# A change to a kernel

A Trainium2 kernel in raw Bass. Each change is traced through the code before it is run; then its result is given, and at the end why.

## The inputs

From the reference program:

~~~python
D_MODEL = 1024
BATCH = 1
SEQ = 512
DEPTH = 2
GRID_W = 64
CTX_LEN = 256
D_MIX = D_MODEL
BRANCH_W = D_MIX // 2
A_HEADS = 8
A_QK = BRANCH_W // (2 * A_HEADS)
A_V = 2 * A_QK
CONV_W = 3
C_HEADS = 8
C_HEAD_DIM = BRANCH_W // C_HEADS
NA_KH = 8
NA_KW = 16
D_GROUPS = 8
D_GROUP_W = BRANCH_W // D_GROUPS
Q_BLOCK = 128
ROPE_BASE = 10000.0
EPS = 1e-6
N_EVEN = (DEPTH + 1) // 2
N_ODD = DEPTH // 2
EVEN_IN = 8 * BRANCH_W
ODD_IN = 6 * BRANCH_W
DEPTH_2 = 1
SSD_HEADS = 8
SSD_HEAD_DIM = 64
SSD_D = SSD_HEADS * SSD_HEAD_DIM
SSD_GROUPS = 2
SSD_STATE = 128
SSD_CONV = 4
SSD_CHUNK = 128
SSD_CONV_DIM = SSD_D + 2 * SSD_GROUPS * SSD_STATE
SSD_COLS = SSD_D + SSD_CONV_DIM + SSD_HEADS
RWKV_HEADS = 8
RWKV_HEAD_DIM = 64
RWKV_D = RWKV_HEADS * RWKV_HEAD_DIM
DECAY_LORA = 64
AAA_LORA = 64
GATE_LORA = 128
RWKV_COLS = 3 * RWKV_D + DECAY_LORA + AAA_LORA + GATE_LORA
RWKV_GN_EPS = 64e-5
D_MIX_2 = SSD_D + RWKV_D
D_IN = SSD_COLS + RWKV_COLS
D_FF = 2816
FFN_CONV = 3
NORM_EPS = 1e-6
def setup_inputs(seed=0):
    out = dict(first_inputs(seed))
    for name, value in second_inputs(seed + 1).items():
        if name != "x":
            out[name + "_2"] = value
    return out
def setup_inputs(seed=0):
    import zlib
    import numpy as np
    out = dict(_drawn_inputs(seed))
    spreads = {}
    factors = {'lam_a': 8.0,
     'rpb_c': 6.343,
     'ssd_conv_b_2': 3.525,
     'ssd_d_2': 3.027,
     'rwkv_w2_2': 8.0,
     'rwkv_a0_2': 4.118,
     'rwkv_k_k_2': 3.667,
     'rwkv_k_a_2': 2.803,
     'rwkv_ln_w_2': 3.634,
     'rwkv_ln_b_2': 8.0,
     'ffn_conv_b_2': 3.793}
    for name, (base, spread) in spreads.items():
        noise = np.random.default_rng([zlib.crc32(name.encode()), seed]).standard_normal(out[name].shape)
        drawn = base * np.exp(spread * noise) if base else spread * noise
        out[name] = __import__('jax').numpy.asarray(drawn.astype(out[name].dtype))
    for name, factor in factors.items():
        out[name] = (out[name] * factor).astype(out[name].dtype)
    return out
~~~

## The kernel

This version passes the check below. Parts that the changes do not touch are left out, as marked.

~~~python
import math
from contextlib import ExitStack
import concourse.bass as bass
import numpy as np
from concourse import mybir
F32 = mybir.dt.float32
F32R = mybir.dt.float32r
ALU = mybir.AluOpType
ACT = mybir.ActivationFunctionType
AX = mybir.AxisListType
P = 128
D = 1024
KD = D // P
S = 512
L = 256
TX = S // P
TC = L // P
NT = TX + TC
ST = S + L
BW = 512
FT = BW // P
EPS = 1e-6
BANK = 512
A_HEADS = 8
A_QK = 32
# ... lines 26 to 40 left out
SSD_HEADS = 8
# ... lines 42 to 46 left out
FF_T = D_FF // P
class Steps:
    def __init__(self, eng, sem, base=0):
        self.eng, self.sem, self.base, self.n = eng, sem, base, 0
    def inc(self, instruction):
        self.n += 1
        instruction.then_inc(self.sem, 1)
        return self.n
    def link(self, instruction):
        self.inc(instruction)
        self.eng.wait_ge(self.sem, self.base + self.n)
# ... lines 58 to 77 left out
def bank(env, b, width=BANK, at=0):
    return env.PS[:, b * BANK + at : b * BANK + at + width]
CW = 256
# ... lines 81 to 83 left out
        self.env, self.prefix, self.offset = env, prefix, offset
# ... lines 85 to 88 left out
class Ring:
    def __init__(self, env, name, source, chunks, parts, ahead=False):
        self.env, self.nc, self.source, self.chunks, self.parts = env, env.nc, source, chunks, parts
        self.hi_done, self.lo_done = env.semaphore(name + "_weights_hi"), env.semaphore(name + "_weights_lo")
# ... lines 93 to 117 left out
    def hi(self, act, i, s, freed=None):
        act.wait_ge(self.env.raw_in[s], self.base[s] + 16 + 16 * i)
        if freed is not None:
            act.wait_ge(*freed)
        self.nc.scalar.copy(self.slot(2 * i + s, s)[:, 0], self.env.raw[s][:]).then_inc(self.hi_done, 1)
    def lo(self, eng, c, s, on=None):
        eng.wait_ge(self.hi_done, c + 1)
        parts = self.slot(c, s)
        (on or self.nc.gpsimd).tensor_tensor(parts[:, 1], self.env.raw[s][:], parts[:, 0].bitcast(F32), ALU.subtract).then_inc(
            self.lo_done, 1)
# ... lines 128 to 133 left out
    def transposed(self, s, f, out, tokens, cols=P):
# ... lines 135 to 137 left out
    def transposed_step(self, s, f, out, tokens, k, cols=P):
# ... lines 139 to 145 left out
        env = self.env
# ... lines 147 to 157 left out
def weight_halves(env, name, offsets, order=(0, 1)):
    wide = [env.at(f"{name}_half{i}", [P, 2, KD, BANK], F32R, offset) for i, offset in enumerate(offsets)]
    return wide, [wide[order[c // 2]][:, :, :, c % 2 * CW : (c % 2 + 1) * CW] for c in range(D // CW)]
def split_hi(env, mix, g, t, tok=None):
    tok = env.tok if tok is None else tok
    return env.nc.scalar.copy(tok[:, 0, g * FT : (g + 1) * FT, t * P : (t + 1) * P], mix[g][:, :, t * P : (t + 1) * P])
def split_lo(env, eng, mix, g, t, tok=None):
    tok = env.tok if tok is None else tok
    cols = slice(t * P, (t + 1) * P)
    hi = tok[:, 0, g * FT : (g + 1) * FT, cols].bitcast(F32)
    return eng.tensor_tensor(tok[:, 1, g * FT : (g + 1) * FT, cols], mix[g][:, :, cols], hi, ALU.subtract)
def stage_out(env, name, streams, mix, ring, wide, next_ring, lead, home_free, junk, first_side=0, split_tiles=1, begun=0):
    nc = env.nc
    jobs = [(x, t, t0 + t, gate, gain, shift) for x, n, t0, gate, gain, shift in streams for t in range(n)]
# ... lines 172 to 174 left out
    lead_chunks, lead_tokens = lead
    sem = lambda n: env.semaphore(f"{name}_{n}")
    mix_hi, mix_lo, product, squared, based, root_ready, gated, added = (
        sem("mix_hi"), sem("mix_lo"), sem("product"), sem("squared"), sem("based"), sem("root"), sem("gated"), sem("added"))
    resquared, reroot, inverse, scaled, turned, affine_done, hi_done, lo_done, step = (
        sem("resquared"), sem("reroot"), sem("inverse"), sem("scaled"), sem("turned"), sem("affine"), sem("hi_done"), sem("lo_done"),
        sem("step"))
    ss = junk[:, D + 2 * P : D + 2 * P + 4 * tiles].rearrange("p (t x) -> p t x", x=4)
    y, diag = junk[:, 0:D], [junk[:, D + j * P : D + (j + 1) * P] for j in range(2)]
    out = lambda i, h=0, n=2: env.PS[:, (2 * (i % 2) + h) * BANK : (2 * (i % 2) + h + n) * BANK]
    back = lambda i: env.PS[:, (4 + 2 * (i % 2)) * BANK : (6 + 2 * (i % 2)) * BANK].rearrange("p (k t) -> p k t", t=P)
# ... lines 186 to 192 stand in the diff
    with nc.Block() as block:
        @block.sync
        def _(sp):
            for s in range(2):
                sp.wait_ge(ring.lo_done, ring.chunks - 1 + s)
# ... lines 198 to 204 stand in the diff
        def _(act):
            def split(i):
                for g in range(groups(i)):
                    split_hi(env, mix, g, jobs[i][2]).then_inc(mix_hi, 1)
            def square(i, h):
                if done[i, h] > 1:
                    act.wait_ge(squared, done[i, h] - 1)
                act.wait_ge(product, done[i, h])
                nc.scalar.activation(
                    y[:, h * BANK : (h + 1) * BANK], out(i, side(i, h), 1), ACT.Square, scale=D**-0.5, accum_out=ss[:, i, h : h + 1]).then_inc(squared, 1)
            def root(i):
                act.wait_ge(squared, done[i, 1])
                act.wait_ge(based, i + 1)
                nc.scalar.activation(ss[:, i, 1:2], ss[:, i, 1:2], ACT.Sqrt, bias=ss[:, i, 0:1]).then_inc(root_ready, 1)
            def norm(i):
                x, t = jobs[i][0:2]
                act.wait_ge(added, i + 1)
                nc.scalar.activation(y, x[:, t, :], ACT.Square, scale=D**-0.5, accum_out=ss[:, i, 2:3]).then_inc(resquared, 1)
                act.wait_ge(resquared, i + 1)
                nc.scalar.activation(ss[:, i, 2:3], ss[:, i, 2:3], ACT.Sqrt, bias=env.eps[:]).then_inc(reroot, 1)
# ... lines 225 to 227 left out
                nc.scalar.activation(diag[i % 2], env.ident[:], ACT.Copy, scale=ss[:, i, 2:3]).then_inc(scaled, 1)
            def hi(i):
                act.wait_ge(affine_done, i + 1)
# ... lines 231 to 239 stand in the diff
                if i == tiles - 2:
                    for s in range(2):
# ... lines 242 to 256 left out
        def _(pe):
            def multiply(i, h, turned_tile=None):
                for c in (half_chunk(i, h), half_chunk(i, h) + 1):
                    pe.wait_ge(ring.lo_done, c + 1)
                if i >= split_tiles:
                    pe.wait_ge(mix_lo, splits(i + 1))
                if h == 0 and i >= 2:
# ... lines 264 to 270 stand in the diff
                    for n, (wp, tp) in enumerate(PASSES):
                        m = nc.tensor.matmul(
                            out(i, side(i, h), 1), env.tok[:, tp, k, cols(i)], wide[side(i, h)][:, wp, k, :], start=step_k == 0 and n == 0, stop=step_k == KD - 1 and n == 2)
# ... lines 274 to 284 left out
            for n in range(2 * lead_chunks):
                c, f = n // 2, n % 2
                if f == 0:
                    pe.wait_ge(next_ring.lo_done, c + 1)
                pe.wait_ge(added, tiles - 1 + c)
                pe.wait_ge(lo_done, lead_tokens // P)
# ... lines 291 to 297 stand in the diff
                            bank(env, n, lead_tokens), next_ring.parts[c][:, wp, k, f * P : (f + 1) * P], env.tok[:, tp, k, 0:lead_tokens],
                            start=k == 0 and i == 0, stop=k == KD - 1 and i == 2)
        @block.vector
        def _(dve):
            st = Steps(dve, step)
            def split(i):
                for g in range(groups(i)):
                    dve.wait_ge(mix_hi, splits(i) + g + 1)
                    split_lo(env, nc.vector, mix, g, jobs[i][2]).then_inc(mix_lo, 1)
            def residual(i):
                x, t, _at, gate = jobs[i][0:4]
                r = ss[:, i, 1:2]
                dve.wait_ge(squared, done[i, 0])
                nc.vector.tensor_scalar(ss[:, i, 0:1], ss[:, i, 0:1], EPS, None, ALU.add).then_inc(based, 1)
                dve.wait_ge(root_ready, i + 1)
                st.link(nc.vector.reciprocal(r, r))
                nc.vector.scalar_tensor_tensor(out(i), out(i), r, gate, ALU.mult, ALU.mult).then_inc(gated, 1)
                dve.wait_ge(gated, i + 1)
                nc.vector.tensor_tensor(x[:, t, :], out(i), x[:, t, :], ALU.add).then_inc(added, 1)
            def invert(i):
                q = ss[:, i, 2:3]
                dve.wait_ge(reroot, i + 1)
                nc.vector.reciprocal(q, q).then_inc(inverse, 1)
            def affine(i):
# ... lines 322 to 324 left out
                if shift is not None:
                    st.link(m)
                    m = nc.vector.tensor_tensor(back(i), back(i), wide_column(shift), ALU.add)
                m.then_inc(affine_done, 1)
            def lo(i):
# ... lines 330 to 338 stand in the diff
                residual(i)
                invert(i)
                residual(i + 1)
                affine(i)
                if i < tiles - 2:
                    lo(i)
                invert(i + 1)
                affine(i + 1)
                if i == tiles - 2:
                    lo(i)
                lo(i + 1)
E_Z, E_G, E_O, E_Q, E_K = range(5)
EVEN_EARLY, EVEN_LATE, EVEN_BEGUN = 8, 6, 2
MOD_FIRST, MOD_LATE, MW = 8, 16, CW // 4
def mod_product(env, b, cond, slot, at=0):
# ... lines 354 to 382 left out
def stage_even_mixer(env, ring, out_ring, wide, pT, vN, taps, homes, mix):
    nc, A = env.nc, env.A
    EARLY, TILES = 2 * EVEN_EARLY, 2 * (EVEN_EARLY + EVEN_LATE)
    GROUP = P // A_QK
# ... lines 387 to 391 left out
    with ExitStack() as ctx:
        sem = lambda n: env.semaphore("even_" + n)
        sb = lambda n, shape: ctx.enter_context(nc.sbuf_tensor("mixer_" + n, shape, F32))
        front = Region(env, "front", homes["turned"])
        cond, npre = front("cond", [P, KD, 32]), front("npre", [P, 2, KD, 2])
        lam, lam_t, lam_s, ss = front("lam", [P, 4, A_QK]), front("lam_t", [P, A_QK]), front("lam_s", [P, 2]), front("ss", [P, NT])
# ... lines 398 to 422 left out
        OT = pT[:, E_O * FT : (E_O + 1) * FT, :]
# ... lines 424 to 432 left out
        lam_dot, lam_exp, step = sem("lam_dot"), sem("lam_exp"), sem("step")
        squares, mean_ready, root_ready, inverse_ready, scaled, scaled_c, turned_in, raw_even, raw_odd = (
# ... lines 435 to 441 left out
        tile_ready, x_out, c_copied, c_multiplied, silu_done, v_ready, v_out = (
            sem("tile_ready"), sem("x_out"), sem("c_copied"), sem("c_multiplied"), sem("silu_done"), sem("v_ready"), sem("v_out"))
        x_ready, c_ready = sem("x_ready"), sem("c_ready")
        stacked, scores_ready = env.even_stacked, [sem(f"scores{m}") for m in range(2)]
        max_ready, exp_done, combined, turned = [sem(f"max{m}") for m in range(2)], [sem(f"exp{m}") for m in range(2)], sem("combined"), sem("turned")
        turned_out, pv_ready, o_out, unit_step = sem("turned_out"), sem("pv"), sem("o_out"), sem("unit_step")
# ... lines 448 to 454 stand in the diff
        jobs = [(s, k) for k in range(KD) for s in streams]
        x_bank = lambda n: bank(env, 6 if n >= EARLY else (6, 5)[n % 2])
        c_bank = lambda n: bank(env, 7 if n >= EARLY else (7, 4)[n % 2], L)
        v_bank = lambda n: bank(env, 6 + n % 2, CW)
        vjobs = [(s, t) for s in range(2) for t in range(NT)]
# ... lines 460 to 470 left out
        chunk = lambda n: n // 2 + (2 if n >= EARLY else 0)
        X_WORK, C_WORK = 6 * KD, 3 * KD
        issued = lambda work: 2 * LED - 1 + work * 2 // 17
        x_after = lambda n: (issued((n - EARLY) * (X_WORK + C_WORK) + X_WORK) - 1) // 2
        c_after = lambda n: (issued((n - EARLY + 1) * (X_WORK + C_WORK)) - 1) // 2
# ... lines 476 to 479 left out
        def x_made(eng, n):
            eng.wait_ge(*((tile_ready, n + 1) if n < EARLY else (x_ready, n - EARLY + 1)))
        def c_made(eng, n):
            eng.wait_ge(*((tile_ready, n + 1) if n < EARLY else (c_ready, n - EARLY + 1)))
# ... lines 484 to 486 left out
        with nc.Block() as block:
            @block.sync
            def _(sp):
                def weights(c):
                    sp.dma_start(env.raw[c % 2][:], A["w_in_even"][c]).then_inc(env.raw_in[c % 2], 16)
                def head(h):
                    if h >= 2:
                        sp.wait_ge(scores_ready[1], NT * (h - 1))
                    if h == GROUP:
                        sp.wait_ge(head_lo_done, 8)
                    lo = [head_lo[j][:, h // GROUP :: 2, :] for j in range(2)]
                    load_even_head(sp, h, [[head_hi[j][:] for j in range(2)], lo], stack, stacked)
                sp.dma_start(cond[:], A["cond"]).then_inc(cond_in, 16)
                sp.dma_start(env.X[:], A["x"].rearrange("(t p) d -> p t d", p=P)).then_inc(x_in, 16)
# ... lines 501 to 548 left out
            def _(pool):
                def lo(j):
                    k = jobs[j][1]
                    pool.wait_ge(hi_done, j + 1)
                    pool.wait_ge(normed_c_odd if k % 2 else normed_c_even, k // 2 + 1)
                    nc.gpsimd.tensor_tensor(job_part(j, 1), job_norm(j), job_part(j, 0).bitcast(F32), ALU.subtract).then_inc(lo_c, 1)
# ... lines 555 to 568 left out
            def _(pe):
# ... lines 570 to 754 left out
                for n in range(2, EARLY):
# ... lines 756 to 760 left out
                    pe.wait_ge(x_out, n - 1)
# ... lines 762 to 765 left out
                    ring.transposed(s, f, (x_bank(n), c_bank(n)), ((0, S), (S, ST))).then_inc(tile_ready, 1)
# ... lines 767 to 769 left out
                for n, (s, t) in enumerate(vjobs):
                    if t == 0:
                        pe.wait_ge(ring.lo_done, EVEN_EARLY + s + 1)
                    if n == 0:
                        pe.wait_ge(x_out, EARLY - 1)
                    elif n == 1:
                        pe.wait_ge(c_multiplied, products(EARLY - 1))
# ... lines 777 to 785 stand in the diff
                    if n == V_LED:
                        pe.wait_ge(late_affine, 2)
                        pe.wait_ge(x_out, EARLY)
                        pe.wait_ge(c_multiplied, products(EARLY))
# ... lines 790 to 793 left out
                for n in range(EARLY, TILES):
# ... lines 795 to 797 left out
                    if n == EARLY:
                        pe.wait_ge(v_out, len(vjobs) - 1)
                    else:
                        pe.wait_ge(x_out, n)
                    for c, out, tokens, ready in ((0, x_bank(n), slice(0, S), x_ready), (1, c_bank(n), slice(S, ST), c_ready)):
                        if c and n == EARLY:
# ... lines 804 to 833 left out
            def _(act):
# ... lines 835 to 840 left out
                act.dma_start(env.subln[:], A["subln"]).then_inc(small_in, 16)
# ... lines 842 to 938 left out
                for n in range(EARLY):
                    if not product(n):
                        copied(n)
                    if n == 3 * FT - 1:
                        act.wait_ge(x_out, n + 1)
# ... lines 944 to 958 left out
                for u in range(LED, UNITS + 2):
# ... lines 960 to 967 left out
                    for n in range(EARLY, TILES):
                        if u == c_after(n):
                            if not product(n):
                                copied(n)
                            if n % 2 and chunk(n) + 2 < ring.chunks:
                                c = chunk(n) + 2
                                ring.hi(act, c // 2, c % 2, (c_ready, n - EARLY + 1))
                        if u == c_after(n) + 1 and product(n):
                            f = n % FT
                            act.wait_ge(c_multiplied, products(n + 1))
                            act.wait_ge(x_out, n + 1)
# ... lines 979 to 986 left out
                out_ring.hi(act, 0, 0)
                act.wait_ge(o_mean, 1)
                nc.scalar.activation(root[:], env.PS[:, T0 : T0 + P], ACT.Sqrt).then_inc(o_root, 1)
                out_ring.hi(act, 0, 1)
                act.wait_ge(x_ready, TILES - EARLY)
                for t in range(EVEN_BEGUN):
                    split_hi(env, mix, 1, t, env.out_tok).then_inc(mixed_hi, 1)
                for n, a in ((TILES - 2, 0), (TILES - 1, FT - 1)):
                    if a:
                        copied(n)
# ... lines 997 to 1002 stand in the diff
                def added(n, b):
                    keep = [*range(8, 12), *range(20, 24)]
                    out = gate_rows[:, keep.index(n) * MW : (keep.index(n) + 1) * MW] if n in keep else mod_row[:, n * MW : (n + 1) * MW]
                    return nc.vector.tensor_tensor(out, bank(env, b, MW), bmod[:, n * MW : (n + 1) * MW], ALU.add)
                def affines(l, b, done):
                    cols = bank(env, b, 4 * MOD_FIRST).rearrange("p (j k r) -> p j k r", j=2, k=KD)
                    nc.vector.scalar_tensor_tensor(env.gain[:, l], cols[:, 1], 1.0, npre[:, l], ALU.add, ALU.mult).then_inc(done, 1)
                    nc.vector.tensor_copy(env.shift[:, l], cols[:, 0]).then_inc(done, 1)
# ... lines 1011 to 1013 left out
                def affine_part(n):
                    cols = bank(env, 2 + n % 2, 4).rearrange("p (k r) -> p k r", r=2)
                    tiles = slice(2 * n % KD, 2 * n % KD + 2)
                    dve.wait_ge(cols_ready, n + 1)
                    if n < MOD_FIRST // 2:
                        m = nc.vector.tensor_copy(env.shift[:, 0, tiles], cols)
                    else:
                        m = nc.vector.scalar_tensor_tensor(env.gain[:, 0, tiles], cols, 1.0, npre[:, 0, tiles], ALU.add, ALU.mult)
# ... lines 1022 to 1029 left out
                def lo(j):
                    dve.wait_ge(hi_done, j + 1)
                    dve.wait_ge(normed_x, jobs[j][1] + 1)
                    nc.vector.tensor_tensor(job_part(j, 1), job_norm(j), job_part(j, 0).bitcast(F32), ALU.subtract).then_inc(lo_x, 1)
# ... lines 1034 to 1042 left out
                dve.wait_ge(step, st.n)
                dve.wait_ge(squares, NT // 2)
                nc.vector.tensor_scalar(ss[:], ss[:], 1.0 / D, EPS, ALU.mult, ALU.add).then_inc(mean_ready, 1)
# ... lines 1046 to 1052 left out
                nc.vector.reciprocal(ss[:], ss[:]).then_inc(inverse_ready, 1)
                dve.wait_ge(inverse_ready, 1)
                for x, t, at in each[:TX]:
                    nc.vector.tensor_scalar(xs[:, at, :], x[:, t, :], ss[:, at : at + 1], None, ALU.mult).then_inc(scaled, 1)
# ... lines 1057 to 1139 left out
                def maximum(u, m):
                    _, _, n, _ = unit(u)
                    dve.wait_ge(scores_ready[m], u + 1)
                    nc.vector.tensor_reduce(neg_max[:, m : m + 1], score(m, n), AX.X, ALU.max, negate=True).then_inc(max_ready[m], 1)
# ... lines 1144 to 1154 left out
                def gate_row(i):
# ... lines 1156 to 1159 left out
                    nc.vector.tensor_tensor(env.gate[g], rows, env.gate[source], ALU.mult).then_inc(rows_read, 1)
# ... lines 1161 to 1167 left out
                for n in range(EARLY):
# ... lines 1169 to 1175 left out
                    if n >= EARLY - 2:
                        for i in (2 * (n - EARLY + 2), 2 * (n - EARLY + 2) + 1):
                            head_rest(i, 0)
                for n, (s, t) in enumerate(vjobs):
                    if n == 2:
# ... lines 1181 to 1187 stand in the diff
                        unit_steps(n - V_LED)
                for u in range(LED, UNITS + 1):
                    unit_steps(u)
                    if u - 1 in SPLITS:
                        head_rest(SPLITS.index(u - 1), 1)
                    for n in range(EARLY, TILES):
# ... lines 1194 to 1200 left out
                def normed_head(f):
                    dve.wait_ge(spread_ready, f + 1)
                    for j, (a, b) in enumerate(((0, S), (S, ST))):
                        m = nc.vector.tensor_tensor(OT[:, f, a:b], bank(env, spread_banks[f] + j, b - a), OT[:, f, a:b], ALU.mult)
                    m.then_inc(o_normed, 1)
                def gate_head(f):
# ... lines 1207 to 1213 stand in the diff
                dve.wait_ge(pv_ready, PAIRS)
                nc.vector.memset(head_mean[:], 0.0).then_inc(mean_made, 1)
# ... lines 1216 to 1221 left out
                x_evacuated(TILES - 1)
                for f in range(FT):
                    normed_head(f)
                for f in range(FT - 1):
                    gate_head(f)
# ... lines 1227 to 1232 stand in the diff
        sb = lambda scope, name, shape: scope.enter_context(nc.sbuf_tensor("even_" + name, shape, F32))
        pT_at = nc.sbuf_base
        group = 4 * FT * ST
        pT, vN = sb(layer, "pT", [P, 5 * FT, ST]), sb(layer, "v", [P, NT, BW])
        ring = Ring(env, "even", A["w_in_even"], 8 * BW // CW, env.operands("even", ST), ahead=True)
# ... lines 1238 to 1242 left out
        wide, chunks = weight_halves(env, "out0", (env.parts_at, pT_at + E_Q * group), (1, 0))
        out_ring = Ring(env, "out0", A["w_out"][0], D // CW, chunks, ahead=True)
        env.out_tok = env.at("out0_token_parts", [P, 2, KD, ST], F32R, env.tok_at)
        mix = [pT[:, g * FT : (g + 1) * FT, :] for g in (E_G, E_Z)]
        stage_even_mixer(env, ring, out_ring, wide, pT, vN, taps, homes, mix)
        env.tok = env.out_tok
        env.ring = Ring(env, "odd", A["w_in_odd"], sum(ODD_CHUNKS) + 4, env.chunk_parts("odd"), ahead=True)
# ... lines 1250 to 1256 stand in the diff
def stage_odd_proj(env, ring, pT, kT, vN, uN, tables, v_kept):
    nc = env.nc
    ONLY_X, KEYS = ODD_CHUNKS
    with ExitStack() as ctx:
        sem = lambda name: env.semaphore("odd_" + name)
        tile_ready, x_out, c_out, n_ready, n_out = sem("tile_ready"), sem("x_out"), sem("c_out"), sem("natural_ready"), sem("natural_out")
        tables_in, kept_in, grouped_in = sem("tables_in"), sem("kept_in"), sem("grouped_in")
        x_bank, c_bank = lambda j: bank(env, j % 4), lambda j: bank(env, 4 + j, L)
        jobs = [(ONLY_X + KEYS + s, vN, t) for s in range(2) for t in range(NT)]
        jobs += [(ONLY_X + KEYS + 2 + s, uN, t) for s in range(2) for t in range(TX)]
        with nc.Block() as block:
            @block.sync
            def _(sp):
                ring.load_rest(sp)
                sp.wait_ge(n_out, 2 * NT)
# ... lines 1272 to 1277 left out
                for first, tile, n in ((0, 0, TX), (NA_GROUP * ROWS, NT, NA_SEAMS)):
                    rows = v_kept[first : first + n * P].rearrange("(t p) d -> p t d", p=P)
                    sp.dma_start(vN[:, tile : tile + n, :], rows).then_inc(grouped_in, 16)
                sp.wait_ge(n_ready, 2 * NT + TX)
# ... lines 1282 to 1287 left out
                ring.all_lo(pool, 1)
            @block.tensor
            def _(pe):
# ... lines 1291 to 1302 stand in the diff
                            pe.wait_ge(ring.lo_done, 2 * i + j // 2 + 1)
                        pe.wait_ge(x_out, 4 * i + j - 3)
                        ring.transposed(j // 2, j % 2, (x_bank(j),), ((0, S),)).then_inc(tile_ready, 1)
                for j in range(2 * KEYS):
                    n = 2 * ONLY_X + j
                    tile(j // 2, j % 2, n, n - 3, (x_bank(j), c_bank(j)), ((0, S), (S, ST)))
                for n, (c, _, t) in enumerate(jobs):
                    if t == 0:
                        pe.wait_ge(ring.lo_done, c + 1)
                    if n < 4:
                        pe.wait_ge(x_out, 2 * (ONLY_X + KEYS) + n - 3)
# ... lines 1314 to 1317 left out
            def _(act):
                with act.Fori(0, (ONLY_X + KEYS) // 2) as i:
                    for s in range(2):
                        ring.hi(act, i + 1, s, (tile_ready, 4 * i + 2 * s + 2))
                for j in range(2 * KEYS):
                    act.wait_ge(tile_ready, 2 * ONLY_X + j + 1)
                    nc.scalar.copy(kT[:, j, S:ST], c_bank(j)).then_inc(c_out, 1)
                for s in range(2):
                    ring.hi(act, (ONLY_X + KEYS) // 2 + 1, s, (n_ready, NT * (s + 1)))
            @block.vector
            def _(dve):
                grouped = lambda v: v.rearrange("p (g r c) -> p g r c", r=ROWS, c=NA_GROUP)
                for j in range(FT):
                    dve.wait_ge(tile_ready, j + 1)
                    nc.vector.tensor_copy(grouped(pT[:, j, :]), groups_first(x_bank(j))).then_inc(x_out, 1)
                with dve.Fori(1, ONLY_X // 2) as i:
                    for j in range(4):
                        dve.wait_ge(tile_ready, 4 * i + j + 1)
                        out = pT[:, bass.ds(4 * i + j, 1), :].rearrange("p a t -> p (a t)")
                        nc.vector.tensor_copy(out, x_bank(j)).then_inc(x_out, 1)
                for j in range(2 * KEYS):
                    dve.wait_ge(tile_ready, 2 * ONLY_X + j + 1)
                    nc.vector.tensor_copy(grouped(kT[:, j, 0:S]), groups_first(x_bank(j))).then_inc(x_out, 1)
# ... lines 1341 to 1358 left out
        sem = lambda name: env.semaphore("ff_" + name)
# ... lines 1360 to 1429 left out
def stage_neighbourhood(env, pT, kT, vN, parts, stacks, bias, scored, ring, mix):
# ... lines 1431 to 1436 left out
    with ExitStack() as ctx:
        sem = lambda name: env.semaphore("na_" + name)
        sb = lambda name, shape: ctx.enter_context(nc.sbuf_tensor("na_" + name, shape, F32))
# ... lines 1440 to 1446 left out
        mixed_hi = sem("mixed_hi")
        head_of = lambda u: 2 * (u // (2 * TX)) + u % 2
        query = lambda u: u // 2 % TX
        cols = lambda t: slice(t * P, (t + 1) * P)
        arrived = lambda p: (env.odd_stacked, more_stacked)[p % 2]
        scores_bank, turned_bank, out_bank = lambda u: bank(env, u % 4), lambda u: bank(env, 4 + u % 2), lambda n: (6 + n % 2) * BANK
        with nc.Block() as block:
# ... lines 1454 to 1538 left out
            def _(dve):
                st = Steps(dve, dve_step)
# ... lines 1541 to 1575 left out
def layer_odd(env):
    nc, A = env.nc, env.A
    with ExitStack() as layer:
        sb = lambda name, shape: layer.enter_context(nc.sbuf_tensor("odd_" + name, shape, F32))
        pT = sb("pT", [P, 3 * FT, S])
# ... lines 1581 to 1598 left out
        wide, chunks = weight_halves(env, "out1", (weights_at, kT_at))
        ring = Ring(env, "out1", A["w_out"][1], D // CW, chunks, ahead=True)
# ... lines 1601 to 1604 left out
        mix = [pT[:, g * FT : (g + 1) * FT, :] for g in (O_GN, O_GD)]
        stage_neighbourhood(env, pT, kT, vN, parts, (stacks, more), bias, scored, ring, mix)
        env.ring = Ring(env, "sec", A["w_in_2"], sum(SECOND_CHUNKS), env.chunk_parts("sec2"), ahead=True)
# ... lines 1608 to 1611 left out
RW_TILES = 14
# ... lines 1613 to 1615 left out
TH = TX * SSD_HEADS
HD = 64
MASKED = 1e30
def stage_second(env, ring, pT, mix, pT_at, rest_at, early, dt_consts, feature_consts, loads, W):
# ... lines 1620 to 1622 left out
    with ExitStack() as ctx:
        sem = lambda name: env.semaphore("sec_" + name)
        sb = lambda name, shape, dtype=F32: ctx.enter_context(nc.sbuf_tensor("sec_" + name, shape, dtype))
# ... lines 1626 to 1634 left out
        acs_rows, keep, ss, outside = sb("acs_rows", [TH, P]), sb("keep", [P, RW_TILES]), sb("ss", [P, TX, 2]), sb("outside", [P, P])
        tile_ready, tile_out, z_ready, z_out, based = sem("tile_ready"), sem("tile_out"), sem("z_ready"), sem("z_out"), sem("based")
# ... lines 1637 to 1639 left out
        cum_ready, acs_ready, cum_act, rows_turned, rows_out, step, act_step = (
# ... lines 1641 to 1643 left out
        diag_ready, new_ready, state_ready, kept_ready, y_done, squared, root_ready, inverse, normed, turned, final = (
# ... lines 1645 to 1659 left out
        wide = lambda v, t: v[:, heads(t)].unsqueeze(2).to_broadcast([P, SSD_HEADS, HD])
# ... lines 1661 to 1667 left out
        gate = lambda t: mix[:, 0:FT, tok(t)]
        with nc.Block() as block:
# ... lines 1670 to 1704 left out
            def _(pe):
# ... lines 1706 to 1713 left out
                def tile(j):
                    c = j // 2 if j < CONV else (j - Z) // 2 + 2
                    if j % 2 == 0:
                        pe.wait_ge(ring.lo_done, c + 1)
                    bank_free(j)
                    ring.transposed(c % 2, j % 2, (bank(env, spot(j)),), ((0, S),)).then_inc(tile_ready, 1)
# ... lines 1720 to 1778 left out
                def first_group(t):
                    pe.wait_ge(diff_ready, 2 * t + 1)
                    rows(2 * t + 1)
                    if t:
# ... lines 1783 to 1785 left out
                        for q in range(2):
                            cols = slice(q * 2 * P, (q + 1) * 2 * P)
                            nc.tensor.matmul(bank(env, 7, 2 * P, q * 2 * P), conv[:, T_C + q, tok(t)], state[:, cols], start=True, stop=True)
                    diagonal(2 * t)
                def second_group(t):
                    diagonal(2 * t + 1).then_inc(diag_ready, 1)
                    if t < TX - 1:
                        for q in range(2):
                            cols = slice(q * 2 * P, (q + 1) * 2 * P)
# ... lines 1795 to 1864 left out
            def _(act):
                st = Steps(act, act_step)
# ... lines 1867 to 1979 left out
            def _(dve):
                st = Steps(dve, step)
# ... lines 1982 to 2153 left out
    banks = env.PS[:, first_bank * BANK : (first_bank + TX) * BANK].rearrange("p (j x) -> p j x", x=BANK)
# ... lines 2155 to 2159 left out
    sem = lambda name: env.semaphore("rwf_" + name)
# ... lines 2161 to 2223 left out
def squared_tile(env, G, y, t):
    cols = slice(t * P, (t + 1) * P)
# ... lines 2226 to 2230 left out
def mixed_lo(env, mixed, i):
    hi = mixed_part(env, 0, i).bitcast(F32)
# ... lines 2233 to 2241 left out
def stage_out_rest(env, x, gate, gain, mix, ring, wide, next_ring, junk):
    nc = env.nc
    sem = lambda n: env.semaphore(f"out2_{n}")
    mix_hi, mix_lo, product, squared, based, root_ready, gated, added = (
        sem("mix_hi"), sem("mix_lo"), sem("product"), sem("squared"), sem("based"), sem("root"), sem("gated"), sem("added"))
    resquared, reroot, inverse, scaled, turned, affine_done, hi_done, lo_done, step = (
        sem("resquared"), sem("reroot"), sem("inverse"), sem("scaled"), sem("turned"), sem("affine"), sem("hi_done"), sem("lo_done"),
        sem("step"))
    ss = junk[:, D + 2 * P : D + 2 * P + 4 * TX].rearrange("p (t x) -> p t x", x=4)
# ... lines 2251 to 2253 left out
    cols = lambda i: slice(i * P, (i + 1) * P)
# ... lines 2255 to 2257 left out
    with nc.Block() as block:
# ... lines 2259 to 2292 left out
            def hi(i):
                act.wait_ge(affine_done, i + 1)
                nc.scalar.copy(part(0, i), back(i)).then_inc(hi_done, 1)
# ... lines 2296 to 2349 left out
        def _(dve):
            st = Steps(dve, step)
# ... lines 2352 to 2373 left out
            def lo(i):
                dve.wait_ge(affine_done, i + 1)
                dve.wait_ge(hi_done, i + 1)
                nc.vector.tensor_tensor(part(1, i), back(i), part(0, i).bitcast(F32), ALU.subtract).then_inc(lo_done, 1)
# ... lines 2378 to 2399 left out
def stage_rwkv_core(env, pT, W, G, mixed, y, ring, wide, loads):
    nc, C2 = env.nc, env.C2
    PAIRS = 2 * TX
    with ExitStack() as ctx:
        sem = lambda name: env.semaphore("rwc_" + name)
        product, masked = sem("product"), sem("masked")
        first, t1_out, second, x_out, flipped, xt_out, xt_done = ([sem(f"{n}{b}") for b in range(2)] for n in (
# ... lines 2407 to 2410 left out
        mixed_hi, last_mixed, consts_in = sem("mixed_hi"), sem("last_mixed"), sem("consts_in")
# ... lines 2412 to 2677 left out
def stage_rwkv_post(env, pT, W, G, y, mixed, ring, wide):
    nc, C2 = env.nc, env.C2
    old = env.retired(ring)
    with ExitStack() as ctx:
        sem = lambda name: env.semaphore("rwp_" + name)
        var = ctx.enter_context(nc.sbuf_tensor("rwp_var", [P, P], F32))
        squared, sums_ready, var_ready, root_ready, inverse_ready, spread_ready, normed, weighted, mixed_done = (
            sem("squared"), sem("sums"), sem("var"), sem("root"), sem("inverse"), sem("spread"), sem("normed"), sem("weighted"), sem("mixed_done"))
# ... lines 2686 to 2740 left out
def stage_ffn_up(env, ring, down_ring, fT, yb, taps, conv_b):
    nc, A = env.nc, env.A
    with ExitStack() as ctx:
        sem = lambda name: env.semaphore("ffu_" + name)
        ready, based, conv_done, gated, product_done, hi_done, lo_done, step = (
            sem("ready"), sem("based"), sem("conv"), sem("gated"), sem("product"), sem("f_hi"), sem("f_lo"), sem("step"))
        LOOPS = FF_T // 2
        col = lambda n: bass.ds(n, 1)
        f_part = lambda part, n: fT[:, part, col(n), :].rearrange("p a t -> p (a t)")
        with nc.Block() as block:
# ... lines 2751 to 2805 left out
            def _(dve):
                dve.sem_inc(conv_done, 2)
                dve.sem_inc(lo_done, 2)
                with dve.Fori(0, LOOPS) as i:
                    st = Steps(dve, step, 4 * i)
# ... lines 2811 to 2829 left out
def down_tile(env, ring, fT, c, t, by_half=False):
# ... lines 2831 to 2840 left out
def stage_ffn_down(env, ring, fT, gate, Y, store):
    nc, A = env.nc, env.A
    with ExitStack() as ctx:
        sem = lambda name: env.semaphore("ffd_" + name)
        ss = ctx.enter_context(nc.sbuf_tensor("ffd_ss", [P, TX, 2], F32))
        multiplied, half_ready, squared, mean_ready, root_ready, updated, half_updated, step = (
            sem("multiplied"), sem("half_ready"), sem("squared"), sem("mean"), sem("root"), sem("updated"), sem("half_updated"), sem("step"))
        LOOPS, LAST = FF_T // 4, TX - 1
        CHUNKS_DOWN = FF_T // 2
        total = lambda t: env.PS[:, 2 * t * BANK : (2 * t + 2) * BANK]
        cols = lambda h: slice(h * BANK, (h + 1) * BANK)
        with nc.Block() as block:
            @block.sync
            def _(sp):
# ... lines 2855 to 2858 left out
                for h in range(2):
                    sp.wait_ge(half_updated, h + 1)
# ... lines 2861 to 2865 left out
            def _(pe):
# ... lines 2867 to 2879 left out
                down_tile(env, ring, fT, CHUNKS_DOWN - 1, LAST, lambda m: m.then_inc(half_ready, 1)).then_inc(half_ready, 1)
            @block.scalar
            def _(act):
# ... lines 2883 to 2886 left out
                def root(t):
                    act.wait_ge(mean_ready, t + 1)
                    r = ss[:, t, 1:2] if t == LAST else ss[:, t, 0:1]
                    nc.scalar.activation(r, r, ACT.Sqrt, bias=ss[:, t, 0:1] if t == LAST else 0.0).then_inc(root_ready, 1)
                for t in range(LAST):
                    act.wait_ge(multiplied, CHUNKS_DOWN - 1 + t)
                    if t >= 2:
                        act.wait_ge(updated, t - 1)
                    nc.scalar.activation(Y[:, t % 2, :], total(t), ACT.Square, scale=D**-0.5, accum_out=ss[:, t, 0:1]).then_inc(squared, 1)
                    root(t)
                act.wait_ge(updated, LAST - 1)
                for h in range(2):
                    act.wait_ge(half_ready, h + 1)
                    nc.scalar.activation(
                        Y[:, LAST % 2, cols(h)], bank(env, 2 * LAST + h), ACT.Square, scale=D**-0.5, accum_out=ss[:, LAST, h : h + 1]).then_inc(squared, 1)
                act.wait_ge(squared, TX + 1)
                root(LAST)
            @block.vector
            def _(dve):
                st = Steps(dve, step)
                for t in range(LAST):
                    s = ss[:, t, 0:1]
                    dve.wait_ge(squared, t + 1)
                    nc.vector.tensor_scalar(s, s, EPS, None, ALU.add).then_inc(mean_ready, 1)
                    dve.wait_ge(root_ready, t + 1)
                    st.link(nc.vector.reciprocal(s, s))
# ... lines 2913 to 2926 stand in the diff
    "head": [P, FT, 32], "spread": [P, FT, P],
    "lora": [P, BW], "g2": [P, BW], "ssd_taps": [P, 8, 4], "ssd_conv_b": [P, 8], "mu": [P, RW_TILES],
    "w0": [P, FT], "a0": [P, FT], "k_k": [P, FT], "k_a": [P, FT], "r_k": [P, FT, P], "ssd_norm": [P, FT],
    "dt_bias": [P, TH], "a_log": [P, TH], "ssd_d": [P, BW], "ln_w": [P, FT], "ln_b": [P, FT],
}
def layer_second(env):
    nc, A = env.nc, env.A
    with ExitStack() as block2:
        top = nc.sbuf_base
        with ExitStack() as mixers:
            sb = lambda name, shape: mixers.enter_context(nc.sbuf_tensor("mix_" + name, shape, F32))
            post_mix = sb("post_mix", [P, D])
            mix_at = nc.sbuf_base
            mix = sb("mix", [P, KD, S])
            pT_at = nc.sbuf_base
            pT = sb("pT", [P, 22, S])
# ... lines 2943 to 2947 left out
            EARLY, DT = ("mu", "ssd_taps", "ssd_conv_b"), ("a_log", "upto", "dt_bias", "ones")
            FEATURES = "lora", "reset", "k_k", "w0", "a0", "k_a", "head", "spread"
            loads = const(["ssd_d", "ssd_norm"]) + const(n for n in env.C2 if n not in EARLY + DT + FEATURES + ("ssd_d", "ssd_norm"))
# ... lines 2951 to 2961 left out
            wide, chunks = weight_halves(env, "out2", (env.tok_at + 8 * KD * S, pT_at))
# ... lines 2963 to 2975 left out
def build_program(nc, A, out):
    env = Env()
    env.nc, env.A = nc, A
    env.stage_semaphores = []
    with ExitStack() as ctx:
        sb = lambda name, shape: ctx.enter_context(nc.sbuf_tensor(name, shape, F32))
        env.PS = ctx.enter_context(nc.psum_tensor("banks", [P, 8 * BANK], F32))
        x_at = -(-nc.sbuf_base // 32) * 32
        env.X = sb("resid_x", [P, TX, D])
        env.ident = sb("identity", [P, P])
        env.gain = sb("gain", [P, 2, KD, 2])
        env.shift = sb("shift", [P, 2, KD, 2])
        env.neg_lam = sb("neg_lam", [P, 1])
        env.subln = sb("subln_col", [P, 1])
        env.eps = sb("eps", [P, 1])
        env.pre2, env.pre_ffn = sb("pre_mix", [P, KD]), sb("pre_ffn", [P, KD])
        env.raw_at = nc.sbuf_base
        env.raw = [sb(f"weight_chunk{s}", [P, KD, CW]) for s in range(2)]
        env.raw_in = [ctx.enter_context(nc.semaphore(f"weight_chunk_in{s}")) for s in range(2)]
        env.raw_count = [0, 0]
        env.even_stacked = [ctx.enter_context(nc.semaphore(f"even_stacked{s}")) for s in range(2)]
        env.bias_in = ctx.enter_context(nc.semaphore("na_bias_in"))
        env.odd_stacked = [ctx.enter_context(nc.semaphore(f"odd_stacked{s}")) for s in range(2)]
        env.tok_at = nc.sbuf_base
        sb("operand_home", [P, 2 * KD * ST + 4 * KD * CW])
        env.parts_at = env.tok_at + 8 * KD * ST
# ... lines 3002 to 3013 left out
        env.store = store
# ... lines 3015 to 3103 left out
def host_arrays(I):
# ... lines 3105 to 3117 left out
    a["subln"] = np.ascontiguousarray(np.tile(I["subln_a"][0], 2)[:, None])
# ... lines 3119 to 3131 left out
def kernel(**inputs):
# ... lines 3133 to 3137 left out
    A = {k[3:]: nc.dram_tensor(k, v.shape, mybir.dt.from_np(v.dtype), kind="ExternalInput").ap() for k, v in arrays.items()}
    A["v_kept"] = nc.dram_tensor("v_kept", (S, BW), F32, kind="Internal").ap()
# ... lines 3140 to 3143 left out
~~~

## The check

Each version is built for the chip and then run in the instruction-level simulator with its race detector on. The run must end, and the outputs must be finite and agree with the reference within bounds. A version can fail by a data race, a semaphore race, a deadlock, NaN or inf, wrong values, a read of memory that it has not written, or a refusal by the build. The simulator fills memory that was never written with NaN and refuses most reads of bytes that still belong to an earlier tile.

## Change 1, to the kernel above

~~~diff
--- before.py
+++ after.py
@@ -186,7 +186,7 @@
     side = lambda i, h: h ^ (first_side if i < 2 else 0)
     half_chunk = lambda i, h: 2 * (side(i, h) ^ first_side)
     cols = lambda i: slice(jobs[i][2] * P, (jobs[i][2] + 1) * P)
-    groups = lambda i: 1 if i < split_tiles else 2
+    groups = lambda i: 0 if i < begun else 1 if i < split_tiles else 2
     splits = lambda i: sum(groups(j) for j in range(i))
     part = lambda p, i: env.tok[:, p, :, cols(i)]
     wide_column = lambda v: v.unsqueeze(2).to_broadcast([P, KD, P])
@@ -198,7 +198,8 @@
                 sp.dma_start(env.raw[s][:], next_ring.source[s]).then_inc(env.raw_in[s], 16)
         @block.gpsimd
         def _(pool):
-            ring.lo(pool, 2, 0)
+            if not begun:
+                ring.lo(pool, 2, 0)
             for s in range(2):
                 next_ring.lo(pool, s, s)
         @block.scalar
@@ -231,9 +232,11 @@
                 nc.scalar.copy(part(0, i), back(i)).then_inc(hi_done, 1)
             split(0)
             split(1)
-            ring.hi(act, 1, 0)
+            if not begun:
+                ring.hi(act, 1, 0)
             split(2)
-            ring.hi(act, 1, 1)
+            if not begun:
+                ring.hi(act, 1, 1)
             for i in range(3, tiles):
                 split(i)
             for i in range(0, tiles, 2):
@@ -264,7 +267,7 @@
                     pe.wait_ge(added, i - 1)
                 for step_k in range(FT if h == 0 and i < begun else 0, KD):
                     k = step_k if i >= split_tiles else (step_k + FT) % KD
-                    if i < split_tiles and step_k == FT:
+                    if begun <= i < split_tiles and step_k == FT:
                         pe.wait_ge(mix_lo, splits(i + 1))
                     if step_k == FT and turned_tile is not None:
                         turn(turned_tile)
@@ -291,7 +294,7 @@
                 for k in range(KD):
                     if (n, k) == (0, FT):
                         turn(tiles - 2)
-                    if (n, k) == (lead_chunks, 2):
+                    if (n, k) == (1 if begun else lead_chunks, 2):
                         turn(tiles - 1)
                     for i, (wp, tp) in enumerate(PASSES):
                         nc.tensor.matmul(
@@ -330,9 +333,12 @@
                 dve.wait_ge(affine_done, i + 1)
                 dve.wait_ge(hi_done, i + 1)
                 nc.vector.tensor_tensor(part(1, i), back(i), part(0, i).bitcast(F32), ALU.subtract).then_inc(lo_done, 1)
+            if begun:
+                for c in (2, 3):
+                    ring.lo(dve, c, c % 2, nc.vector)
             for i in range(tiles):
                 split(i)
-                if i == 1:
+                if i == 1 and not begun:
                     dve.wait_ge(ring.lo_done, 3)
                     ring.lo(dve, 3, 1, nc.vector)
             for i in range(0, tiles, 2):
@@ -448,7 +454,7 @@
         squared, mean_made, bias_made, o_mean, o_root, inverted, spread_ready, o_normed, mixed_hi, x_back = (
             sem("squared"), sem("mean_made"), sem("bias_made"), sem("o_mean"), sem("o_root"), sem("inverted"), sem("spread"), sem("o_normed"),
             sem("mixed_hi"), sem("x_back"))
-        mixed_lo = sem("mixed_lo")
+        mixed_lo, head_done = sem("mixed_lo"), sem("head_done")
         SMALL = 16 * 7
         streams = [(env.X, TX, 0, 0), (env.CX, TC, TX, 1)]
         each = [(x, t, t0 + t) for x, n, t0, _r in streams for t in range(n)]
@@ -777,9 +783,9 @@
                     else:
                         pe.wait_ge(v_out, n - 1)
                     ring.natural(s, t, v_bank(n)).then_inc(v_ready, 1)
-                    if n == 0:
+                    if n == 1:
                         late_mod(MOD_LATE - 1)
-                    if n == 1:
+                    if n == 2:
                         pe.wait_ge(late_added, MOD_LATE)
                         pe.wait_ge(rope_done, 2 * FT)
                         mod_columns(env, 2, mod_row, range(12, 20)).then_inc(late_cols, 1)
@@ -997,6 +1003,12 @@
                     act.wait_ge(x_out, n + 1)
                     act.wait_ge(c_copied, copies(n + 1))
                     gated(a, FT - 1 if a == 0 else FT)
+                act.wait_ge(c_ready, TILES - 2 - EARLY)
+                for s in range(2):
+                    out_ring.hi(act, 1, s)
+                act.wait_ge(head_done, FT)
+                for t in range(EVEN_BEGUN):
+                    split_hi(env, mix, 0, t, env.out_tok).then_inc(mixed_hi, 1)
             @block.vector
             def _(dve):
                 st = Steps(dve, step)
@@ -1181,7 +1193,7 @@
                         dve.wait_ge(late_cols, 1)
                         affines(1, 2, late_affine)
                     dve.wait_ge(v_ready, n + 1)
-                    if n == 0:
+                    if n == 1:
                         late_sum(MOD_LATE - 1)
                     nc.vector.tensor_copy(vN[:, t, s * CW : (s + 1) * CW], v_bank(n)).then_inc(v_out, 1)
                     if V_LED <= n < V_LED + LED:
@@ -1207,7 +1219,7 @@
                     gate = pT[:, E_G * FT + f, :]
                     dve.wait_ge(silu_done, 2 if f < FT - 1 else 3)
                     dve.wait_ge(o_normed, f + 1)
-                    nc.vector.scalar_tensor_tensor(gate, OT[:, f, :], env.subln[:], gate, ALU.mult, ALU.mult).then_inc(step, 1)
+                    nc.vector.scalar_tensor_tensor(gate, OT[:, f, :], env.subln[:], gate, ALU.mult, ALU.mult).then_inc(head_done, 1)
                 dve.wait_ge(exp_done[0], UNITS)
                 dve.wait_ge(unit_step, us.n)
                 nc.vector.scalar_tensor_tensor(sum_zero[:], sum_zero[:], EPS, sum_zero[:], ALU.mult, ALU.mult).then_inc(bias_made, 1)
@@ -1227,6 +1239,10 @@
                 gate_row(1)
                 gate_row(2)
                 gate_head(FT - 1)
+                dve.wait_ge(head_done, FT)
+                for t in range(EVEN_BEGUN):
+                    dve.wait_ge(mixed_hi, EVEN_BEGUN + t + 1)
+                    split_lo(env, nc.vector, mix, 0, t, env.out_tok)
 def layer_even(env):
     nc, A = env.nc, env.A
     with ExitStack() as layer:
@@ -1250,7 +1266,7 @@
         norm = lambda r: (env.gain[:, 1, :, r], env.shift[:, 1, :, r])
         stage_out(
             env, "out0", [(env.X, TX, 0, env.gate[0], *norm(0)), (env.CX, TC, TX, env.gate[1], *norm(1))],
-            mix, out_ring, wide, env.ring, (1, S), 2 * NT - 2, pT[:, E_O * FT : (E_O + 1) * FT, :].rearrange("p f t -> p (f t)"), 1,
+            mix, out_ring, wide, env.ring, (2, S), 2 * NT - 2, pT[:, E_O * FT : (E_O + 1) * FT, :].rearrange("p f t -> p (f t)"), 1,
             EVEN_BEGUN, EVEN_BEGUN)
 O_Q, O_GN, O_GD = range(3)
 ODD_CHUNKS = 6, 2
@@ -1291,12 +1307,9 @@
                 def tile(s, f, n, free, out, tokens):
                     if f == 0:
                         pe.wait_ge(ring.lo_done, n // 2 + 1)
-                    if free is not None:
-                        pe.wait_ge(x_out, free)
+                    pe.wait_ge(x_out, free)
                     ring.transposed(s, f, out, tokens).then_inc(tile_ready, 1)
-                pe.sem_inc(tile_ready, 2)
-                for j in (2, 3):
-                    tile(j // 2, j % 2, j, None, (x_bank(j),), ((0, S),))
+                pe.sem_inc(tile_ready, 4)
                 with pe.Fori(1, ONLY_X // 2) as i:
                     for j in range(4):
                         if j % 2 == 0:
@@ -2913,14 +2926,17 @@
                     st.link(nc.vector.scalar_tensor_tensor(Y[:, t % 2, :], total(t), s, gate, ALU.mult, ALU.mult))
                     nc.vector.tensor_tensor(env.X[:, t, :], env.X[:, t, :], Y[:, t % 2, :], ALU.add).then_inc(updated, 1)
                 s = ss[:, LAST, 1:2]
-                dve.wait_ge(squared, LAST + 1)
-                nc.vector.tensor_scalar(ss[:, LAST, 0:1], ss[:, LAST, 0:1], EPS, None, ALU.add).then_inc(mean_ready, 1)
+                dve.wait_ge(updated, LAST)
+                for h in range(2):
+                    dve.wait_ge(squared, LAST + h + 1)
+                    st.inc(nc.vector.tensor_tensor(Y[:, 1 - LAST % 2, cols(h)], bank(env, 2 * LAST + h), gate[:, cols(h)], ALU.mult))
+                    if h == 0:
+                        nc.vector.tensor_scalar(ss[:, LAST, 0:1], ss[:, LAST, 0:1], EPS, None, ALU.add).then_inc(mean_ready, 1)
                 dve.wait_ge(root_ready, TX)
                 st.link(nc.vector.reciprocal(s, s))
                 for h in range(2):
-                    x, y = env.X[:, LAST, cols(h)], Y[:, LAST % 2, cols(h)]
-                    st.link(nc.vector.scalar_tensor_tensor(y, bank(env, 2 * LAST + h), s, gate[:, cols(h)], ALU.mult, ALU.mult))
-                    nc.vector.tensor_tensor(x, x, y, ALU.add).then_inc(half_updated, 1)
+                    x, y = env.X[:, LAST, cols(h)], Y[:, 1 - LAST % 2, cols(h)]
+                    nc.vector.scalar_tensor_tensor(x, y, s, x, ALU.mult, ALU.add).then_inc(half_updated, 1)
 ROWS2 = ("dt_bias", "a_log", "ssd_d")
 SHAPES2 = {
     "upto": [P, P], "ones": [P, P], "centre": [P, P], "reset": [P, S], "masks": [P, 5, HD], "level": [P, LEVELS, HD], "eye": [P, HD],
~~~

### Trace

1. Diff, in order.
 - `stage_out`: `groups(i)` becomes 0 for `i < begun`. Pool and ACT drop their work on chunks 2 and 3 when begun. PE's mid-step `mix_lo` wait is narrowed. `turn(tiles - 1)` stays at `(1, 2)` when begun. DVE does both `ring.lo` calls first.
 - Mixer: adds `head_done`; moves `late_mod`, `late_sum` and `mod_columns` one v job later; ACT adds `out_ring.hi(act, 1, s)` and group-0 `split_hi`; `gate_head` increments `head_done` instead of `step`; DVE adds group-0 `split_lo`.
 - `layer_even`: lead (1, S) becomes (2, S).
 - Odd projection: `sem_inc(tile_ready, 4)`, and tiles 2 and 3 are removed.
 - FFN down: the last tile multiplies by gate early into `Y[:, 0]`, then one fused update.

2. Split counts, with `begun = split_tiles = 2` and 6 tiles. `groups` is 0,0,2,2,2,2, so `splits(2)` = 0, `splits(3)` = 2 and `splits(6)` = 8. ACT increments `mix_hi` twice per tile from tile 2. DVE at i=2 waits for 1 and 2. PE at i=2 waits `mix_lo` ≥ 2, at i=5 ≥ 8. Tiles 0 and 1 have no wait in this block. Calls with begun = 0 get the old expressions, since `0 <= i < split_tiles` and `not begun` reproduce them.

3. Who writes tiles 0 and 1 of group 0 now? `mix[0]` is E_G, and `gate_head` writes `pT[:, E_G * FT + f, :]`. It runs for f = 0,1,2 and then 3, so `head_done` ends at 4 = FT. ACT waits for 4, then `split_hi(env, mix, 0, t, env.out_tok)` for t = 0,1. `mixed_hi` already stands at 2 from group 1 and goes to 3 and 4; DVE waits `EVEN_BEGUN + t + 1` = 3, 4. Both parts land at k 0..3, columns 0..255. In `stage_out`, `k = (step_k + FT) % KD` puts k 0..3 at steps 4..7. The split_lo has no increment, and its reader is in the next block; the old last `gate_head` was likewise read only across that block boundary, with no wait of its own in `split(0)`. The boundary therefore orders DVE's tail with ACT and PE.

4. Are those out_tok bytes still the projection's operands? The x tiles read tokens 0..511, and ACT has passed `act.wait_ge(x_ready, TILES - EARLY)` = 12, the last one. The c tiles read `slice(S, ST)`, columns 512 and up. The v jobs precede the late tiles on PE. The even operand layout is left out; `parts_at = tok_at + 8 * KD * ST` = 49152 bytes matches [2, KD, ST] in fp32. With that layout the columns are free.

5. `out_ring.hi(act, 1, s)` before the even ring has ended: a possible overwrite? `weight_halves(..., (1, 0))` puts chunks 2 and 3 in `wide[0]` at `parts_at`, [2, 8, 512] fp32, 32768 bytes. The hi part of both chunks is the first 16384 bytes, which is one [2, 8, 256] even slot, slot 0 if slots are laid in order. Its last user is chunk 14: `chunk(n) = n // 2 + 2` gives 14 for n = 24,25. The wait is `c_ready` ≥ 28-2-16 = 10, reached by n=25, and that tile's x product precedes it on PE. Chunk 15, n = 26,27, lies in slot 1, bytes 16384..32767, which only the lo part touches; that is written in the next block. The constant fits exactly the bytes touched.

6. Is raw[s] filled with chunks 2,3 inside the mixer? `stage_out`'s sync code is printed and loads only `next_ring.source`, so the loads of out chunks 2,3 belong to left-out earlier lines. `hi` waits `raw_in` at base + 32. Those loads must follow lo of chunks 0,1, which depend on hi calls earlier on ACT. No cycle back to `head_done` is printed.

7. `lo_done` in stage_out: DVE does chunk 2 (`hi_done` 3), then chunk 3 (`hi_done` 4), giving 3 and 4 from one engine. SP waits 3 then 4 before refilling raw[0] and raw[1]. ACT's hi readers of raw ended in the mixer. PE's first multiply uses chunks 0,1 (`half_chunk(0,0)` = 0), and the multiplies of tiles 0 and 1 at h = 1 wait for 3 and 4.

8. Lead of two chunks: n = 0..3 writes banks 0..3. For c=0 `added` ≥ 5 frees banks 0,1 (tile 4); for c=1 ≥ 6 frees banks 2,3 (tile 5). `next_ring.lo_done` 1, 2 come from Pool. `lo_done` ≥ 4 covers 512 tokens; DVE reaches lo(3) in its i=2 trip. `turn(4)` at (0,4), `turn(5)` at (1,2) write banks 4..7. Can DVE stall? residual(5) needs only products before the lead; affine(4) needs turn(4), affine(5) needs turn(5), and both precede the `added` ≥ 6 wait, which residual(5) supplies. No circle.

9. Odd projection: banks 0..3 hold tiles 0..3 from the lead. DVE waits 1..4 and copies `x_bank(j)`. The loop starts at i=1 with `x_out` ≥ 1 for bank 0; the last trip i=2, j=3 waits 8. ACT's first hi calls wait for 2 and 4, already met; the slots of chunks 0,1 were last read by the lead. A PE `sem_inc` is a sequencer increment, which the Trainium skill's PSUM page calls no completion signal, but the lead matmuls lie in the prior block and the same form served banks 0,1 across that boundary. Later calls keep numeric `free` values, so dropping the None test is safe.

10. Late modulation. PE: n=0 natural; n=1 natural then late_mod(15); n=2 waits `v_out` ≥ 1, natural, waits `late_added` 16, then columns into bank 2. DVE: n=0 copy; n=1 waits v_ready 2, late_sum(15), copy; n=2 waits `late_cols`. Each wait is met. Could V_LED be 1? Then PE at n=1 would wait for `late_affine` 2, which DVE gives at n=2, after unit_steps(0) at n=1, which needs scores PE has not issued; the old version would hang too. So V_LED ≥ 2, and with 2 the columns precede the affine wait. late_mod's bank is left out; if it were bank 7, natural(1) would now be hit. No printed line places it there.

11. `step` in the mixer loses uncounted increments. The count `st.n` never included them, so waits of the form `step` ≥ st.n are still reached.

12. FFN tail, LAST = 3. `updated` ≥ 3 ends the read of `Y[:, 0]` by tile 2. ACT's squares go to `Y[:, 1]`. DVE reads bank 6 after `squared` ≥ 4, bank 7 after ≥ 5, while ACT's second square is on bank 7; no shared bank. EPS is added to ss column 0 once `squared` ≥ 4; column 1 is ACT's at that time. root(3) waits `mean_ready` 4 and `squared` 5. `st.inc` twice then `st.link` makes the wait cover both Y halves and the reciprocal, which answers the Trainium skill's VectorE warning on same-engine reads. The fused y*s + x equals total*gate*s + x, in place over identical bytes, and SP stores on `half_updated` 1, 2.

13. Every followed suspicion closes on printed lines, apart from left-out layouts (even slot order, late_mod's bank). The riskiest new access is the ACT write of out chunks 2,3 hi over even slot 0, closed by `act.wait_ge(c_ready, TILES - 2 - EARLY)`. The forecast is a pass, with a race in those hidden layouts as the residual.

Verdict before the run: it passes the check (chance of passing: 82 in 100).

### Result

The version passed the check. It also gave the right result on a Trainium2 chip.

## Why change 1 passed

A near version failed with a data race:

~~~text
PsumBankConflict: PSUM bank conflict (core 0): DVE READ(banks) and the earlier Activation READ(banks) both use PSUM bank 6, partitions 0-31, and nothing orders them: the earlier instruction is Activation instruction #826 and engine DVE is only synchronized with Activation instructions through #825.
Prior Instruction I-14907 : ACT Activation wait:S[ffd_half_ready]>=1 out=[dt.float32@ffn_conv_13696_set+1024:[[2048, 128], [1, 512]], dt.float32@ffd_ss_set+6:[[8, 128], [1, 1]]] in=[dt.float32@banks_set+3072:[[4096, 128], [1, 512]], 0, 0.03125, 0] func=ActivationFunctionType.Square  update:S[ffd_squared]++1
[cut]
~~~

From that version to this one:

~~~diff
--- before.py
+++ after.py
@@ -2929,8 +2929,7 @@
                 dve.wait_ge(updated, LAST)
                 for h in range(2):
-                    dve.wait_ge(half_ready, h + 1)
+                    dve.wait_ge(squared, LAST + h + 1)
                     st.inc(nc.vector.tensor_tensor(Y[:, 1 - LAST % 2, cols(h)], bank(env, 2 * LAST + h), gate[:, cols(h)], ALU.mult))
                     if h == 0:
-                        dve.wait_ge(squared, LAST + 1)
                         nc.vector.tensor_scalar(ss[:, LAST, 0:1], ss[:, LAST, 0:1], EPS, None, ALU.add).then_inc(mean_ready, 1)
                 dve.wait_ge(root_ready, TX)
~~~

The place most easily broken is the last tile of the FFN down stage. The change moves DVE's read of the product ahead of `dve.wait_ge(root_ready, TX)`, to a moment when ACT may still be squaring the halves of that same product.

ACT's square of half h reads `bank(env, 2 * LAST + h)`, which is bank 6 and then bank 7, and increments `squared`. The three earlier tiles give 3, so the halves give 4 and 5. DVE waits `squared, LAST + h + 1`, again 4 and 5, before its `tensor_tensor` on the same bank. While ACT squares bank 7, DVE may only be on bank 6.

The near version waited `half_ready, h + 1`, which PE increments and ACT also waits for. The same PE increment could then release both engines, and nothing ordered DVE's read after ACT's. The message names ACT's Square with `wait:S[ffd_half_ready]>=1`, input `banks_set+3072` = 6 * 512, against a DVE read of bank 6. Its `squared` wait stood only after the multiply. The same clash on bank 7 is likely, but not run.

The rule comes from the message and the Trainium skill's PSUM page: two engines on one bank and quadrant collide even when both only read. `dve.wait_ge(updated, LAST)` frees `Y[:, 0]`, and `st.link` covers both halves before the fused update.

The trace in hindsight. Step 12 decided it: it gives `squared` ≥ 4 for bank 6 and ≥ 5 for bank 7 and concludes "no shared bank". Step 13 ranked the write over even slot 0 as riskiest, while the near run shows the FFN tail as the place that actually broke.

Steps 4 and 5 rested on the left-out operand layout, step 6 on left-out loads, and step 10 on the left-out bank of `late_mod` and the value of `V_LED`. The pass settles these for the simulated run: no clash, overwrite or hang was found. The separately reported right result on the chip agrees, though it does not prove each of those orders.

To carry over. When a change lets DVE read a PSUM bank earlier, check that its read and ACT's read of that bank are ordered, for instance by a wait on the completion of ACT's read, and not merely both released by the same PE increment.
